# A change to a kernel

A Trainium2 kernel in Tile for eight cores. Each change is traced through the code before it is run; then its result is given, and at the end why.

## The inputs

From the reference program:

~~~python
D_MODEL = 1024
BATCH = 1
SEQ = 512
DEPTH = 1
MEM_LEN = 256
RMS_EPS = 1e-6
SB_HEADS = 16
SB_HEAD_DIM = 64
SB_WIDTH = SB_HEADS * SB_HEAD_DIM
SB_BLOCK = 128
CONV_WIDTH = D_MODEL
CONV_K = 3
IN_COLS = 3 * SB_WIDTH + 3 * CONV_WIDTH + 2 * D_MODEL
IN_SPLITS = (SB_WIDTH, 2 * SB_WIDTH, 3 * SB_WIDTH,
             3 * SB_WIDTH + CONV_WIDTH, 3 * SB_WIDTH + 2 * CONV_WIDTH, 3 * SB_WIDTH + 3 * CONV_WIDTH,
             3 * SB_WIDTH + 3 * CONV_WIDTH + D_MODEL)
XATTN_HEADS = 4
XATTN_HEAD_DIM = D_MODEL // XATTN_HEADS
PEER_HEADS = 8
PEER_N_KEYS = 128
PEER_N_EXPERTS = PEER_N_KEYS * PEER_N_KEYS
PEER_KEY_DIM = 256
PEER_HALF = PEER_KEY_DIM // 2
PEER_TOPK = 16
PEER_TOKEN_CHUNK = 128
kernel_name = "hybrid_sb_shortconv_xmem_peer"
_drawn_inputs = setup_float32
def setup_float32(seed: int = 0) -> dict:
    key = jax.random.key(0)
    ks = jax.random.split(key, 24)
    def w(k, shape, fan_in):
        return jax.random.normal(k, shape, jnp.float32) * (fan_in ** -0.5)
    def gain(k, shape):
        return 1.0 + 0.02 * jax.random.normal(k, shape, jnp.float32)
    L = DEPTH
    return {
        "x": jax.random.normal(ks[0], (BATCH, SEQ, D_MODEL), jnp.float32),
        "mem": jax.random.normal(ks[1], (BATCH, MEM_LEN, D_MODEL), jnp.float32),
        "norm_mix": gain(ks[2], (L, D_MODEL)),
        "w_in": w(ks[3], (L, D_MODEL, IN_COLS), D_MODEL),
        "conv_w": w(ks[4], (L, CONV_K, CONV_WIDTH), CONV_K),
        "w_branch_attn": w(ks[5], (L, SB_WIDTH, D_MODEL), SB_WIDTH),
        "w_branch_conv": w(ks[6], (L, CONV_WIDTH, D_MODEL), CONV_WIDTH),
        "w_out": w(ks[7], (L, D_MODEL, D_MODEL), D_MODEL),
        "norm_xattn": gain(ks[8], (L, D_MODEL)),
        "norm_mem": gain(ks[9], (L, D_MODEL)),
        "xattn_wq": w(ks[10], (L, D_MODEL, XATTN_HEADS * XATTN_HEAD_DIM), D_MODEL),
        "xattn_wk": w(ks[11], (L, D_MODEL, XATTN_HEADS * XATTN_HEAD_DIM), D_MODEL),
        "xattn_wv": w(ks[12], (L, D_MODEL, XATTN_HEADS * XATTN_HEAD_DIM), D_MODEL),
        "xattn_wo": w(ks[13], (L, XATTN_HEADS * XATTN_HEAD_DIM, D_MODEL), XATTN_HEADS * XATTN_HEAD_DIM),
        "norm_ffn": gain(ks[14], (L, D_MODEL)),
        "peer_w_query": w(ks[15], (L, D_MODEL, PEER_HEADS * PEER_KEY_DIM), D_MODEL),
        "peer_sub_keys": w(ks[16], (L, PEER_HEADS, 2, PEER_N_KEYS, PEER_HALF), PEER_HALF),
        "peer_u": w(ks[17], (L, PEER_N_EXPERTS, D_MODEL), D_MODEL),
        "peer_v": w(ks[18], (L, PEER_N_EXPERTS, D_MODEL), PEER_HEADS),
        "norm_final": gain(ks[19], (D_MODEL,)),
    }
def setup_float32(seed=0):
    import zlib
    import numpy as np
    out = dict(_drawn_inputs(seed))
    spreads = {}
    factors = {'norm_xattn': 8.0, 'norm_mem': 6.338, 'norm_final': 8.047, 'norm_ffn': 8.0}
    for name, (base, spread) in spreads.items():
        noise = np.random.default_rng([zlib.crc32(name.encode()), seed]).standard_normal(out[name].shape)
        drawn = base * np.exp(spread * noise) if base else spread * noise
        out[name] = __import__('jax').numpy.asarray(drawn.astype(out[name].dtype))
    for name, factor in factors.items():
        out[name] = (out[name] * factor).astype(out[name].dtype)
    return out
def setup_inputs():
    return {k: jnp.asarray(v).astype(jnp.bfloat16) for k, v in setup_float32(0).items()}
~~~

## The kernel

This version passes the check below. Parts that the changes do not touch are left out, as marked.

~~~python
import concourse.bass as bass
import concourse.tile as tile
from concourse import mybir
from concourse.kernels.custom_comms import mesh
F32 = mybir.dt.float32
F16 = mybir.dt.float16
BF = mybir.dt.bfloat16
I32 = mybir.dt.int32
ACT = mybir.ActivationFunctionType
ALU = mybir.AluOpType
AX = mybir.AxisListType
G = [list(range(8))]
ENG = mybir.EngineType
# ... lines 14 to 24 left out
def kernel(tc, ins, outs):
# ... lines 26 to 28 left out
    pe, dve, act, pool, sp = nc.tensor, nc.vector, nc.scalar, nc.gpsimd, nc.sync
    with tc.sbuf_pool(name="const", bufs=1) as cst, tc.sbuf_pool(name="wbig", bufs=9) as wbig:
        identh = cst.tile([128, 128], F16, name="identh")
        identb = cst.tile([128, 128], BF, name="identb")
        negtri = cst.tile([128, 128], F16, name="negtri")
        negone = cst.tile([128, 128], F16, name="negone")
        onesb = cst.tile([128, 128], BF, name="onesb")
        madd = cst.tile([128, 128], F16, name="madd")
        sel = cst.tile([128, 16], F16, name="sel")
        selK = cst.tile([128, 8, 128], F16, name="selK")
        selB = cst.tile([128, 8, 16], F32, name="selB")
        epst = cst.tile([128, 1], F32, name="epst")
        dve.memset(epst[:], 1e-6)
        dve.memset(identh[:], 0.0)
        pool.affine_select(out=identh[:], in_=identh[:], pattern=[[-1, 128]], compare_op=ALU.not_equal,
                           fill=1.0, base=0, channel_multiplier=1)
        dve.tensor_copy(identb[:], identh[:])
        dve.memset(negone[:], -1.0)
        dve.memset(onesb[:], 1.0)
        pool.affine_select(out=negtri[:], in_=negone[:], pattern=[[-1, 128]], compare_op=ALU.is_ge,
                           fill=0.0, base=0, channel_multiplier=1)
        dve.memset(madd[:], 0.0)
        pool.affine_select(out=madd[:], in_=madd[:], pattern=[[1, 128]], compare_op=ALU.is_gt,
                           fill=NEG, base=0, channel_multiplier=-1)
        with nc.allow_low_precision(reason="zeros and ones"):
            dve.tensor_reduce(out=sel[:], in_=identh[:].rearrange("p (r i) -> p i r", r=8), axis=AX.X, op=ALU.add)
        gain_rows = cst.tile([35, 128], BF, name="gain_rows")
        gains = cst.tile([128, 35], F32, name="gains")
        gmix, gxat, gffn, cw = (gains[:, 0:8], gains[:, 8:16], gains[:, 24:32], gains[:, 32:35])
        gfin = cst.tile([128, 128], BF, name="gfin")
        kv_all = cst.tile([128, 8, 2, 256], F16, name="kv_all")
        yg = cst.tile([128, 8, 4, 64], F16, name="yg")
        xoT = cst.tile([128, 8, 64], F32, name="xoT")
        h1 = cst.tile([128, 8, 64], F32, name="h1")
        h2 = cst.tile([128, 8, 64], F32, name="h2")
        h2h = cst.tile([128, 4, 8, 16], F16, name="h2h")
        keysT = cst.tile([128, 2, 128], BF, name="keysT")
        xg = cst.tile([128, 8, 8, 64], F16, name="xg")
        iota_key = cst.tile([128, 2, 128], I32, name="iota_key")
        iota_pq = cst.tile([128, 112], I32, name="iota_pq")
        iota16 = cst.tile([128, 2, 16, 16], F16, name="iota16")
        iotaR = cst.tile([128, 128, 8], F16, name="iotaR")
        def rstd_of(dst, src, parts):
            t = cst.tile([parts, src.shape[-1]], F32, name="rs_ln", tag="rs_ln", bufs=2)
            act.activation(t[:], src, ACT.Ln, bias=epst[0:parts], scale=1.0 / 1024)
            act.activation(dst, t[:], ACT.Exp, scale=-0.5)
# ... lines 75 to 83 stand in the diff
        wqry = cst.tile([128, 8, 256], BF, name="wqry")
        def peer(lp, psp, UT, ga, Gr):
            def xgk(k):
                return xg[:, :, k, :]
            def gav(e):
                return ga[e // 8][:, e % 8].rearrange("p (t r i) -> p r t i", t=4, r=8)
            qh = lp.tile([128, 2, 512], F16, name="qh")
            lstT = [lp.tile([48, 8, 2, 16], F16, name=f"lstT{p}") for p in range(2)]
            L = [lp.tile([128, 3, 2, 16], F16, name=f"L{p}") for p in range(2)]
            Gs = [lp.tile([128, 8, 16, 32], F16, name=f"Gs{p}") for p in range(2)]
            umm = {}
            def query(s):
                p = psp.tile([128, 8, 64], F32, name="mm", tag="mm", bufs=4)
                for k in range(8):
                    pe.matmul(p[:], lhsT=wqry[:, k, 128 * s:128 * s + 128], rhs=xgk(k), start=(k == 0), stop=(k == 7))
                src = p[:].rearrange("p r (t i) -> p r t i", t=4)
                dst = qh[:, s].rearrange("p (t r i) -> p r t i", t=4, r=8)
                if s:
                    dve.tensor_copy(dst, src)
# ... lines 103 to 109 stand in the diff
            def gelu(e):
                act.activation(gav(e), umm[e][:].rearrange("p r (t i) -> p r t i", t=4), ACT.Gelu_apprx_tanh)
            st = [{}, {}]
            def scores(p):
                sc = psp.tile([128, 2, 2, 128], F32, name="sc", tag="tk", bufs=2)
                for t in range(2):
                    for s in range(2):
                        pe.matmul(sc[:, t, s], lhsT=qh[:, s, 256 * p + 128 * t:256 * p + 128 * t + 128],
                                  rhs=keysT[:, s, :], start=True, stop=True)
                st[p]["sc"] = sc
            def tl(name, shape, dt):
                return lp.tile(shape, dt, name=name, tag=name, bufs=1)
            def topk(p):
                d = st[p]
                em = tl("em", [128, 2, 2, 128], I32)
                dve.scalar_tensor_tensor(out=em[:].rearrange("a t s n -> a t (s n)"),
                                         in0=d["sc"][:].bitcast(I32).rearrange("a t s n -> a t (s n)"), scalar=-128,
                                         in1=iota_key[:].rearrange("a s n -> a (s n)").unsqueeze(1).to_broadcast([128, 2, 256]),
# ... lines 128 to 139 left out
                for t in range(2):
                    dve.tensor_tensor(out=cd[:, t, 0:64].rearrange("a (b c) -> a b c", c=16),
                                      in0=tv[:, t, 0, 0:4].unsqueeze(2).to_broadcast([128, 4, 16]),
                                      in1=tv[:, t, 1, :].unsqueeze(1).to_broadcast([128, 4, 16]), op=ALU.add)
                    dve.tensor_tensor(out=cd[:, t, 64:112].rearrange("a (b c) -> a b c", c=4),
                                      in0=tv[:, t, 0, 4:16].unsqueeze(2).to_broadcast([128, 12, 4]),
                                      in1=tv[:, t, 1, 0:4].unsqueeze(1).to_broadcast([128, 12, 4]), op=ALU.add)
# ... lines 147 to 197 left out
            def send_lists(p):
                pl = psp.tile([48, 2, 128], F16, name="pl", tag="tk", bufs=2)
                for t in range(2):
                    pe.transpose(pl[:, t], st[p]["lst"][:, t].rearrange("p a b -> p (a b)"), identh[:])
                for t in range(2):
                    dve.tensor_copy(lstT[p][:, :, t, :], pl[:, t].rearrange("p (r i) -> p r i", r=8))
                mesh.tile_mesh_alltoall_device(tc, L[p][:], lstT[p][:], "R (q k) S t i -> S (R k) q t i", sizes={"k": 16},
                                               replica_groups=G, stream="g")
            AB = {}
            def onehot(c):
                A = lp.tile([128, 128, 8], F16, name="A", tag="A", bufs=2)
                B = lp.tile([128, 128, 8], F16, name="B", tag="B", bufs=2)
                Lf = L[c // 4][:].rearrange("p q t i -> p q (t i)")
                def bc(q):
                    return Lf[:, q, 8 * (c % 4):8 * (c % 4) + 8].unsqueeze(1).to_broadcast([128, 128, 8])
                dve.tensor_tensor(out=B[:], in0=iotaR[:], in1=bc(1), op=ALU.is_equal)
                dve.tensor_tensor(out=A[:], in0=iotaR[:], in1=bc(0), op=ALU.is_equal)
                dve.tensor_tensor(out=A[:], in0=A[:], in1=bc(2), op=ALU.mult)
                AB[c] = A, B
            def gmm(c):
                A, B = AB[c]
                for g in range(2):
                    p = psp.tile([128, 4, 128], F32, name="gp", tag="gp", bufs=2)
                    for l in range(4):
                        pe.matmul(p[:, l], lhsT=B[:, :, 4 * g + l], rhs=A[:, :, 4 * g + l], start=True, stop=True)
                    l0 = 8 * (c % 4) + 4 * g
                    act.copy(Gs[c // 4][:].rearrange("p s i l -> p l (s i)")[:, l0:l0 + 4, :], p[:])
            def send_g(p):
                mesh.tile_mesh_alltoall_device(tc, Gr[p][:], Gs[p][:], "R p S i l -> S p R i l", replica_groups=G, stream="g")
            def gamul(p, e):
                gv = ga[e // 8][:, e % 8, 256 * p:256 * p + 256].rearrange("p (t r i) -> p r t i", t=2, r=8)
                dve.tensor_tensor(out=gv, in0=gv, in1=Gr[p][:, :, e, :].rearrange("p r (t i) -> p r t i", t=2), op=ALU.mult)
            with tc.manual_schedule(engines={ENG.PE, ENG.Activation, ENG.DVE}):
                query(0)
                query(1)
                u_mm(0)
                scores(0)
                scores(1)
                topk(0)
# ... lines 237 to 260 stand in the diff
        def tail(lp, psp, ga):
            part = [lp.tile([128, 1024], F16, name="part", tag="part", bufs=2) for t in range(4)]
            rcv = [lp.tile([128, 1024], F16, name=f"rcv{t}") for t in range(4)]
            fg = [lp.tile([128, 8, 128], BF, name="fg", tag="fg", bufs=2) for t in range(4)]
            def v_half(t, hf):
                p = psp.tile([128, 512], F32, name="mm", tag="mm", bufs=4)
                for e in range(16):
                    pe.matmul(p[:], lhsT=ga[e // 8][:, e % 8, 128 * t:128 * t + 128],
                              rhs=vp[e // 4][:, e % 4, 512 * hf:512 * hf + 512], start=(e == 0), stop=(e == 15))
                if hf:
                    dve.tensor_copy(part[t][:, 512:1024], p[:])
                else:
                    act.copy(part[t][:, 0:512], p[:])
            def fin(t):
                p = psp.tile([128, 128], F32, name="fs", tag="tk", bufs=2)
                pe.matmul(p[:], lhsT=h2h[:, t].rearrange("p k i -> p (k i)"), rhs=identh[:], start=True, stop=False)
                for k in range(8):
                    pe.matmul(p[:], lhsT=selK[:, k, :], rhs=rcv[t][:, 128 * k:128 * k + 128], start=False, stop=(k == 7))
# ... lines 279 to 284 stand in the diff
                rstd_of(frs[:], pr[:], 128)
                fo = lp.tile([128, 128], BF, name="fo", tag="fo", bufs=2)
                dve.scalar_tensor_tensor(out=fo[:], in0=p[:], scalar=frs[:], in1=gfin[:], op0=ALU.mult, op1=ALU.mult)
                mesh.tile_mesh_allgather_device(tc, fg[t][:], fo[:], "R (k i) d -> S (R i) k d", sizes={"k": 8},
                                                replica_groups=G, stream="o")
                sp.dma_start(out=out[128 * t:128 * t + 128], in_=fg[t][:])
            with tc.manual_schedule(engines={ENG.PE, ENG.Activation, ENG.DVE}):
                explog()
# ... lines 293 to 305 stand in the diff
                sp.dma_start(out=t[:], in_=ins["x"][0, 128 * i:128 * i + 128])
                xt.append(t)
            for i, n in enumerate(["norm_mix", "norm_xattn", "norm_mem", "norm_ffn"]):
                sp.dma_start(out=gain_rows[8 * i:8 * i + 8], in_=ins[n][0].rearrange("(k p) -> k p", p=128))
            sp.dma_start(out=gain_rows[32:35], in_=ins["conv_w"][0, :, bass.ds(pid * 128, 128)])
            win = ins["w_in"][0].rearrange("(k p) n -> p k n", p=128)
            def wcol(name, off, width):
                t = ep.tile([128, 8, width], BF, name=name)
                sp.dma_start(out=t[:], in_=win[:, :, bass.ds(pid * width + off, width)])
# ... lines 315 to 318 left out
            w_g = wcol("w_g", 6144, 256)
# ... lines 320 to 322 left out
            mt = []
            for i in range(2):
                t = cst.tile([128, 1024], BF, name=f"mt{i}")
                sp.dma_start(out=t[:], in_=ins["mem"][0, 128 * i:128 * i + 128])
                mt.append(t)
            wk = cst.tile([128, 8, 128], BF, name="wk")
            wv = cst.tile([128, 8, 128], BF, name="wv")
            sp.dma_start(out=wk[:], in_=ins["xattn_wk"][0].rearrange("(p k) n -> p k n", k=8))
            sp.dma_start(out=wv[:], in_=ins["xattn_wv"][0].rearrange("(p k) n -> p k n", k=8))
            xo = cst.tile([64, 1024], BF, name="xo")
            for i in range(4):
                sp.dma_start(out=xo[16 * i:16 * i + 16], in_=ins["x"][0, bass.ds(pid * 16 + 128 * i, 16)])
            keys = cst.tile([128, 2, 128], BF, name="keys")
            sp.dma_start(out=keys[:], in_=ins["peer_sub_keys"][0, 0].rearrange("c n d -> n c d"))
# ... lines 337 to 349 stand in the diff
            xnT = ep.tile([128, 8, 512], F16, name="xnT")
            def norm_rows(tl, dst, g, strided, eng_i):
                ss = ep.tile([128, 1], F32, name="ss", tag="ss", bufs=4)
                rs = ep.tile([128, 1], F32, name="rs", tag="rs", bufs=4)
                junk = ep.tile([128, 1024], BF, name="junk", tag="junk", bufs=1)
                act.activation(junk[:], tl[:], ACT.Square, accum_out=ss[:])
                rstd_of(rs[:], ss[:], 128)
                xs = ep.tile([128, 1024], F16, name="xs", tag="xs", bufs=2)
                dve.tensor_scalar(out=xs[:], in0=tl[:], scalar1=rs[:], scalar2=None, op0=ALU.mult)
                tp = ps([128, 8, 128], F16)
                for k in range(8):
                    src = xs[:].rearrange("t (p k) -> t k p", k=8)[:, k] if strided else xs[:, 128 * k:128 * k + 128]
                    pe.transpose(tp[:, k], src, identh[:])
                dve.tensor_tensor(out=dst, in0=tp[:], in1=g.unsqueeze(2).to_broadcast([128, 8, 128]), op=ALU.mult)
            for i in range(4):
                norm_rows(xt[i], xnT[:, :, 128 * i:128 * i + 128], gmix, False, i)
            def proj(w, c0=0):
                p = ps([128, 512])
                for k in range(8):
                    pe.matmul(p[:], lhsT=w[:, k, c0:c0 + 128], rhs=xnT[:, k, :], start=(k == 0), stop=(k == 7))
                return p
            qz = [ep.tile([128, 512], F16, name=f"qz{h}") for h in range(2)]
            kT = ep.tile([128, 512], F16, name="kT")
            vz = [ep.tile([128, 4, 128], F16, name=f"vz{h}") for h in range(2)]
            for h in range(2):
                pool.memset(qz[h][:], 0.0)
# ... lines 376 to 382 left out
                      allow_small_or_imprecise_dtypes=True)
            pool.iota(iotaR[:], pattern=[[1, 128], [0, 8]], base=0, channel_multiplier=0,
                      allow_small_or_imprecise_dtypes=True)
            for k in range(8):
                pool.tensor_copy(selK[:, k, 16 * k:16 * k + 16], sel[:])
            pool.tensor_copy(selB[:], sel[:].unsqueeze(1).to_broadcast([128, 8, 16]))
            a2a1 = ep.tile([128, 8, 4, 64], F16, name="a2a1")
            def a1(item):
                return a2a1[:, :, item, :].rearrange("p s (t i) -> p t s i", t=4)
# ... lines 392 to 417 stand in the diff
                pk = proj(w_k)
                dve.tensor_copy(kT[:], pk[:])
                pv = ps([128, 4, 128])
                for j in range(4):
                    for k in range(8):
                        pe.matmul(pv[:, j], lhsT=xnT[:, k, 128 * j:128 * j + 128], rhs=w_v[:, k, :],
# ... lines 424 to 436 stand in the diff
                    dve.tensor_scalar(out=eg[b][:], in0=eg[b][:], scalar1=1.0, scalar2=None, op0=ALU.add)
                    with nc.allow_low_precision(reason="gate"):
                        dve.reciprocal(a1(2 + b), tsi(eg[b][:]))
                pcx = proj(w_cx)
                cx = ep.tile([128, 512], F32, name="cx", tag="f5", bufs=6)
                act.copy(cx[:], pcx[:])
                weights(3)
                weights(2)
                pcc = proj(w_cc)
                u = ep.tile([128, 514], F32, name="u")
                dve.memset(u[:, 0:2], 0.0)
                dve.tensor_tensor(out=u[:, 2:514], in0=pcc[:], in1=cx[:], op=ALU.mult)
                weights(1)
                weights(0)
                t1 = ep.tile([128, 512], F32, name="t1", tag="f5", bufs=6)
                dve.tensor_scalar(out=t1[:], in0=u[:, 0:512], scalar1=cw[:, 0:1], scalar2=None, op0=ALU.mult)
                dve.scalar_tensor_tensor(out=t1[:], in0=u[:, 1:513], scalar=cw[:, 1:2], in1=t1[:], op0=ALU.mult, op1=ALU.add)
                dve.scalar_tensor_tensor(out=t1[:], in0=u[:, 2:514], scalar=cw[:, 2:3], in1=t1[:], op0=ALU.mult, op1=ALU.add)
                pcb = proj(w_cb)
                dve.tensor_tensor(out=a1(1), in0=tsi(pcb[:]), in1=tsi(t1[:]), op=ALU.mult)
                py = ps([128, 512])
                for j in range(4):
# ... lines 459 to 492 stand in the diff
                    tc.psum_pool(name="ps_m", bufs=1, reuse_waits="tile") as psp:
                def ps(shape, dt=F32):
# ... lines 495 to 504 stand in the diff
                        tp = psp.tile([128, 8, 128], BF, name="tp", tag="tp", bufs=3)
# ... lines 506 to 577 stand in the diff
                with tc.sbuf_pool(name="late", bufs=1, reuse_waits="tile") as lp:
                    peer(lp, psl, UT, ga, Gr)
        with tc.psum_pool(name="ps_t", bufs=1, reuse_waits="tile") as psl:
            with tc.sbuf_pool(name="tail", bufs=1, reuse_waits="tile") as lp:
                tail(lp, psl, ga)
~~~

## The check

Each version is built for the chip and then run in the instruction-level simulator with its race detector on. The run must end, and the outputs must be finite and agree with the reference within bounds. A version can fail by a data race, a semaphore race, a deadlock, NaN or inf, wrong values, a read of memory that it has not written, or a refusal by the build. The simulator fills memory that was never written with NaN and refuses most reads of bytes that still belong to an earlier tile. Tile gives a tile its slot at its first write; tiles of one tag take their slots in the order in which the code first writes them, while other ready work may be reordered; a deadlock over slots is found when the kernel is built.

## Change 1, to the kernel above

~~~diff
--- before.py
+++ after.py
@@ -75,9 +75,20 @@
         def explog():
             tc.keep_in_program_order(act.preload_act_table_set("natural_log_exp_and_others"))
         explog()
+        SYNC = mybir.DependencyInfo(mybir.DependencyClass.Sync, mybir.DependencyReason.DATA)
+        chain = []
+        gate = []
+        def chained(dma):
+            if len(chain) >= 3:
+                tc.add_manual_dep(dma.ins, chain[-3].ins.name, SYNC, reason="shallow load queue")
+            while gate:
+                tc.add_manual_dep(dma.ins, gate.pop().ins.name, SYNC, reason="exchange first")
+            chain.append(dma)
         def wload(src, name):
             t = wbig.tile([128, 4, 1024], BF, name=name, tag="w8")
-            sp.dma_start(out=t[:], in_=src.rearrange("(k p) n -> p k n", p=128))
+            v = src.rearrange("(k p) n -> p k n", p=128)
+            for hf in range(2):
+                chained(sp.dma_start(out=t[:, 2 * hf:2 * hf + 2], in_=v[:, 2 * hf:2 * hf + 2]))
             return t
         def wload2(w, name):
             return [wload(w[0, 512 * i:512 * i + 512], name + str(i)) for i in range(2)]
@@ -103,7 +114,10 @@
                 else:
                     act.copy(dst, src)
             def u_mm(e):
-                p = psp.tile([128, 8, 64], F32, name="mm", tag="mm", bufs=4)
+                if e in (4, 5):
+                    p = psp.tile([128, 8, 64], F32, name="gp", tag="gp", bufs=2)
+                else:
+                    p = psp.tile([128, 8, 64], F32, name="mm", tag="mm", bufs=4)
                 for k in range(8):
                     pe.matmul(p[:], lhsT=UT[:, e, k, :], rhs=xgk(k), start=(k == 0), stop=(k == 7))
                 umm[e] = p
@@ -237,24 +251,27 @@
                 gexp(0)
                 lists(0)
                 topk(1)
-                for e in range(1, 4):
+                for e in range(1, 16):
+                    for g in {6: (0,), 7: (1,), 8: (2,), 9: (3,), 10: (4, 5, 6)}.get(e, (e - 4,) if e > 10 else ()):
+                        gelu(g)
                     u_mm(e)
-                for e in range(16):
-                    if e == 1:
+                    if e == 5:
                         send_lists(0)
-                    if e == 4:
+                    if e == 9:
                         gexp(1)
                         lists(1)
-                    if e == 6:
                         send_lists(1)
-                    gelu(e)
-                    if e + 4 < 16:
-                        u_mm(e + 4)
-                    if e >= 7 and e - 7 < 8:
-                        onehot(e - 7)
-                        gmm(e - 7)
-                        if (e - 7) % 4 == 3:
-                            send_g((e - 7) // 4)
+                    if e >= 10:
+                        onehot(e - 10)
+                        gmm(e - 10)
+                        if e == 13:
+                            send_g(0)
+                for c in (6, 7):
+                    gelu(2 * c)
+                    gelu(2 * c + 1)
+                    onehot(c)
+                    gmm(c)
+                send_g(1)
                 for p in range(2):
                     for e in range(16):
                         gamul(p, e)
@@ -279,6 +296,8 @@
                 fj = lp.tile([128, 128], F32, name="fj", tag="fj", bufs=2)
                 ss = lp.tile([128, 1], F32, name="ss", tag="ss", bufs=2)
                 act.activation(fj[:], p[:], ACT.Square, accum_out=ss[:])
+                return p, ss
+            def fin2(t, p, ss):
                 pr = psp.tile([128, 1], F32, name="fr", tag="gp", bufs=2)
                 pe.matmul(pr[:], lhsT=selB[:].rearrange("p k i -> p (k i)"), rhs=ss[:], start=True, stop=True)
                 frs = lp.tile([128, 1], F32, name="frs", tag="frs", bufs=2)
@@ -293,13 +312,15 @@
                 for t in range(4):
                     v_half(t, 0)
                     if t:
-                        fin(t - 1)
+                        f = fin(t - 1)
                     v_half(t, 1)
+                    if t:
+                        fin2(t - 1, *f)
                     mesh.tile_mesh_alltoall_device(tc, rcv[t][:], part[t][:], "R (S i) d -> S (R i) d", replica_groups=G)
-                fin(3)
-        with tc.sbuf_pool(name="early", bufs=1) as ep, tc.psum_pool(name="ps_e", bufs=8) as psp:
+                fin2(3, *fin(3))
+        with tc.sbuf_pool(name="early", bufs=1) as ep, tc.psum_pool(name="ps_e", bufs=1) as psp:
             def ps(shape, dt=F32):
-                return psp.tile(shape, dt, name="ps", tag="ps")
+                return psp.tile(shape, dt, name="ps", tag="ps", bufs=3)
             xt = []
             for i in range(4):
                 t = ep.tile([128, 1024], BF, name=f"xt{i}", tag="xt", bufs=4)
@@ -337,13 +358,6 @@
             wba = wload2(ins["w_branch_attn"], "wba")
             wbc = wload2(ins["w_branch_conv"], "wbc")
             wout = wload2(ins["w_out"], "wout")
-            wq = wload2(ins["xattn_wq"], "wq")
-            wo = wload2(ins["xattn_wo"], "wo")
-            up = [wload(ins["peer_u"][0, 512 * i:512 * i + 512], f"u{i}") for i in range(4)]
-            sp.dma_start(out=wqry[:], in_=ins["peer_w_query"][0].rearrange("(k p) n -> p k n", p=128))
-            sp.dma_start(out=gfin[:], in_=ins["norm_final"][:].rearrange("(k d) -> k d", k=8).unsqueeze(1)
-                         .to_broadcast([8, 16, 128]))
-            vp = [wload(ins["peer_v"][0, 512 * i:512 * i + 512], f"v{i}") for i in range(4)]
             tg = ps([128, 35], BF)
             pe.transpose(tg[:], gain_rows[:], identb[0:35, 0:35])
             dve.tensor_copy(gains[:], tg[:])
@@ -392,26 +406,32 @@
             def tsi(ap):
                 return ap.rearrange("p (t s i) -> p t s i", t=4, s=8)
             spt, wt, eg = {}, {}, {}
-            def zmm(j, h, last):
-                n = 512 - 128 * j
-                z = ps([128, 512])
-                pe.matmul(z[:, 0:n], lhsT=kT[:, 128 * j:128 * j + 128], rhs=qz[h][:, 128 * j:512], start=True, stop=False)
-                pe.matmul(z[:, 0:128], lhsT=identh[:], rhs=madd[:], start=False, stop=last)
-                return z, n
+            zb = [psp.tile([128, 512], F32, name=f"z{i}") for i in range(5)]
+            zs = {}
+            for h in range(2):
+                zs[0, h] = zb[h][:, 0:512]
+                zs[1, h] = zb[2 + h][:, 0:384]
+                zs[3, h] = zb[2 + h][:, 384:512]
+                zs[2, h] = zb[4][:, 256 * h:256 * h + 256]
+            def zmm(j, h, first):
+                z = zs[j, h]
+                pe.matmul(z, lhsT=kT[:, 128 * j:128 * j + 128], rhs=qz[h][:, 128 * j:512], start=first, stop=False,
+                          skip_group_check=True)
+                pe.matmul(z[:, 0:128], lhsT=identh[:], rhs=madd[:], start=False, stop=True, skip_group_check=True)
             def softplus(j):
                 for h in range(2):
-                    z, n = zmm(j, h, True)
-                    spt[j, h] = ep.tile([128, n], F16, name=f"sp{j}{h}")
-                    act.activation(spt[j, h][:], z[:, 0:n], ACT.Softplus)
+                    spt[j, h] = ep.tile([128, 512 - 128 * j], F16, name=f"sp{j}{h}")
+                    act.activation(spt[j, h][:], zs[j, h], ACT.Softplus)
             def weights(j):
                 for h in range(2):
-                    z, n = zmm(j, h, False)
+                    z = zs[j, h]
                     for jj in range(3, j, -1):
-                        pe.matmul(z[:, 128 * (jj - j):n], lhsT=negone[:], rhs=spt[jj, h][:], start=False, stop=False)
-                    pe.matmul(z[:, 0:n], lhsT=negtri[:], rhs=spt[j, h][:], start=False, stop=True)
-                    wt[j, h] = ep.tile([128, n], F16, name=f"w{j}{h}")
-                    act.activation(wt[j, h][:], z[:, 0:n], ACT.Exp)
-            with tc.manual_schedule(engines={ENG.PE, ENG.Activation}):
+                        pe.matmul(z[:, 128 * (jj - j):], lhsT=negone[:], rhs=spt[jj, h][:], start=False, stop=False,
+                                  skip_group_check=True)
+                    pe.matmul(z, lhsT=negtri[:], rhs=spt[j, h][:], start=False, stop=True, skip_group_check=True)
+                    wt[j, h] = ep.tile([128, 512 - 128 * j], F16, name=f"w{j}{h}")
+                    act.activation(wt[j, h][:], z, ACT.Exp)
+            with tc.manual_schedule(engines={ENG.PE, ENG.Activation, ENG.DVE}):
                 pq = proj(w_q)
                 for h in range(2):
                     act.mul(qz[h][64 * h:64 * h + 64], pq[64 * h:64 * h + 64], 0.125)
@@ -424,13 +444,17 @@
                                   start=(k == 0), stop=(k == 7))
                 for h in range(2):
                     dve.tensor_copy(vz[h][:, :, 64 * h:64 * h + 64], pv[:, :, 64 * h:64 * h + 64])
-                softplus(3)
-                softplus(2)
-                pg = [proj(w_g, 0), None]
-                softplus(1)
-                softplus(0)
+                for h in range(2):
+                    zmm(1, h, True)
+                    zmm(3, h, False)
+                for h in range(2):
+                    zmm(2, h, h == 0)
+                for h in range(2):
+                    zmm(0, h, True)
+                for j in (3, 2, 1, 0):
+                    softplus(j)
                 explog()
-                pg[1] = proj(w_g, 128)
+                pg = [proj(w_g, 128 * b) for b in range(2)]
                 for b in range(2):
                     eg[b] = ep.tile([128, 512], F32, name="eg", tag="f5", bufs=6)
                     act.activation(eg[b][:], pg[b][:], ACT.Exp, scale=-1.0)
@@ -459,34 +483,41 @@
                     for h in range(2):
                         pe.matmul(py[:, 128 * j:512], lhsT=vz[h][:, j, :], rhs=wt[j, h][:], start=(j == 0 and h == 0),
                                   stop=(j == 3 and h == 1))
-                dve.tensor_copy(a1(0), tsi(py[:]))
-            mesh.tile_mesh_alltoall_device(tc, yg[:], a2a1[:], "R p S q l -> S p R q l", replica_groups=G)
-            mnT = cst.tile([128, 8, 256], F16, name="mnT")
-            gm = cst.tile([128, 8], F32, name="gm")
-            gmem_r = cst.tile([128, 8], BF, name="gmem_r")
-            sp.dma_start(out=gmem_r[:], in_=ins["norm_mem"][0].rearrange("(p k) -> p k", k=8))
-            dve.tensor_copy(gm[:], gmem_r[:])
-            for i in range(2):
-                norm_rows(mt[i], mnT[:, :, 128 * i:128 * i + 128], gm[:], True, i)
-            kv = cst.tile([128, 2, 256], F16, name="kv")
-            pkm = ps([128, 256])
-            for k in range(8):
-                pe.matmul(pkm[:], lhsT=wk[:, k, :], rhs=mnT[:, k, :], start=(k == 0), stop=(k == 7))
-            act.copy(kv[:, 0, :], pkm[:])
-            pvm = ps([128, 2, 128])
-            for m in range(2):
+                gate.append(dve.tensor_copy(a1(0), tsi(py[:])))
+                mesh.tile_mesh_alltoall_device(tc, yg[:], a2a1[:], "R p S q l -> S p R q l", replica_groups=G)
+                wq = wload2(ins["xattn_wq"], "wq")
+                px = ps([128, 8, 64], BF)
                 for k in range(8):
-                    pe.matmul(pvm[:, m], lhsT=mnT[:, k, 128 * m:128 * m + 128], rhs=wv[:, k, :], start=(k == 0), stop=(k == 7))
-            act.copy(kv[:, 1, :].rearrange("p (m c) -> p m c", m=2), pvm[:])
-            mesh.tile_mesh_allgather_device(tc, kv_all[:], kv[:], "R p a f -> S p R a f", replica_groups=G, stream="kv")
-            px = ps([128, 8, 64], BF)
-            for k in range(8):
-                pe.transpose(px[:, k], xo[:, 128 * k:128 * k + 128], identb[0:64, 0:64])
-            act.copy(xoT[:], px[:])
-            pkk = ps([128, 2, 128], BF)
-            for c in range(2):
-                pe.transpose(pkk[:, c], keys[:, c], identb[:])
-            act.copy(keysT[:], pkk[:])
+                    pe.transpose(px[:, k], xo[:, 128 * k:128 * k + 128], identb[0:64, 0:64])
+                act.copy(xoT[:], px[:])
+                pkk = ps([128, 2, 128], BF)
+                for c in range(2):
+                    pe.transpose(pkk[:, c], keys[:, c], identb[:])
+                act.copy(keysT[:], pkk[:])
+                mnT = cst.tile([128, 8, 256], F16, name="mnT")
+                gm = cst.tile([128, 8], F32, name="gm")
+                gmem_r = cst.tile([128, 8], BF, name="gmem_r")
+                sp.dma_start(out=gmem_r[:], in_=ins["norm_mem"][0].rearrange("(p k) -> p k", k=8))
+                dve.tensor_copy(gm[:], gmem_r[:])
+                for i in range(2):
+                    norm_rows(mt[i], mnT[:, :, 128 * i:128 * i + 128], gm[:], True, i)
+                kv = cst.tile([128, 2, 256], F16, name="kv")
+                pkm = ps([128, 256])
+                for k in range(8):
+                    pe.matmul(pkm[:], lhsT=wk[:, k, :], rhs=mnT[:, k, :], start=(k == 0), stop=(k == 7))
+                act.copy(kv[:, 0, :], pkm[:])
+                pvm = ps([128, 2, 128])
+                for m in range(2):
+                    for k in range(8):
+                        pe.matmul(pvm[:, m], lhsT=mnT[:, k, 128 * m:128 * m + 128], rhs=wv[:, k, :], start=(k == 0), stop=(k == 7))
+                last_kv = act.copy(kv[:, 1, :].rearrange("p (m c) -> p m c", m=2), pvm[:])
+                mesh.tile_mesh_allgather_device(tc, kv_all[:], kv[:], "R p a f -> S p R a f", replica_groups=G, stream="kv")
+                gate.append(last_kv)
+                wo = wload2(ins["xattn_wo"], "wo")
+                up = [wload(ins["peer_u"][0, 512 * i:512 * i + 512], f"u{i}") for i in range(3)]
+                sp.dma_start(out=wqry[:], in_=ins["peer_w_query"][0].rearrange("(k p) n -> p k n", p=128))
+                sp.dma_start(out=gfin[:], in_=ins["norm_final"][:].rearrange("(k d) -> k d", k=8).unsqueeze(1)
+                             .to_broadcast([8, 16, 128]))
         with tc.sbuf_pool(name="ut", bufs=1, reuse_waits="tile") as utp:
             UT = utp.tile([128, 16, 8, 128], BF, name="UT")
             with tc.sbuf_pool(name="mid", bufs=1, reuse_waits="tile") as mp, \
@@ -495,10 +526,11 @@
                     return psp.tile(shape, dt, name="ps", tag="ps", bufs=5)
                 def dense(w, rhs_of):
                     p = ps([128, 8, 64])
-                    for n in range(8):
-                        for k in range(8):
-                            pe.matmul(p[:, n], lhsT=w[k // 4][:, k % 4, 128 * n:128 * n + 128], rhs=rhs_of(k),
-                                      start=(k == 0), stop=(k == 7))
+                    for kh in range(2):
+                        for n in range(8):
+                            for k in range(4 * kh, 4 * kh + 4):
+                                pe.matmul(p[:, n], lhsT=w[kh][:, k % 4, 128 * n:128 * n + 128], rhs=rhs_of(k),
+                                          start=(n == 0 and k == 0), stop=(k == 7), skip_group_check=True)
                     return p
                 def utrans(*es):
                     for e in es:
@@ -506,72 +538,94 @@
                         for k in range(8):
                             pe.transpose(tp[:, k], up[e // 4][:, e % 4, 128 * k:128 * k + 128], identb[:])
                         (act.copy if e % 2 else dve.tensor_copy)(UT[:, e], tp[:])
-                gat = yg[:, :, 2:4, :]
-                pa = dense(wba, lambda k: yg[:, k, 0, :])
-                pc = dense(wbc, lambda k: yg[:, k, 1, :])
-                ma = mp.tile([128, 8, 64], F32, name="ma", tag="f5", bufs=5)
-                mc = mp.tile([128, 8, 64], F32, name="mc", tag="f5", bufs=5)
-                mg = mp.tile([128, 8, 64], F16, name="mg")
-                dve.tensor_tensor(out=ma[:].rearrange("p (r b) l -> p r b l", b=2), in0=pa[:].rearrange("p (r b) l -> p r b l", b=2), in1=gat[:, 0:4], op=ALU.mult)
-                dve.tensor_tensor(out=mc[:].rearrange("p (r b) l -> p r b l", b=2), in0=pc[:].rearrange("p (r b) l -> p r b l", b=2), in1=gat[:, 4:8], op=ALU.mult)
-                dve.tensor_tensor(out=mg[:], in0=ma[:], in1=mc[:], op=ALU.add)
-                po = dense(wout, lambda k: mg[:, k, :])
-                dve.tensor_tensor(out=h1[:], in0=po[:], in1=xoT[:], op=ALU.add)
-                def norm_cols(h, g, dst):
+                def rows(hf):
+                    return slice(4 * hf, 4 * hf + 4)
+                def norm_cols(h, g, dst, between):
                     sq = mp.tile([128, 8, 64], BF, name="sq", tag="sq", bufs=2)
-                    act.activation(sq[:], h[:], ACT.Square)
                     hg = mp.tile([128, 8, 64], F32, name="hg", tag="f5", bufs=5)
-                    dve.tensor_tensor(out=hg[:], in0=h[:], in1=g.unsqueeze(2).to_broadcast([128, 8, 64]), op=ALU.mult)
                     p = ps([128, 64])
-                    for k in range(8):
-                        pe.matmul(p[:], lhsT=onesb[:], rhs=sq[:, k, :], start=(k == 0), stop=(k == 7))
+                    for hf in range(2):
+                        between(hf)
+                        act.activation(sq[:, rows(hf)], h[:, rows(hf)], ACT.Square)
+                        for k in range(4 * hf, 4 * hf + 4):
+                            pe.matmul(p[:], lhsT=onesb[:], rhs=sq[:, k, :], start=(k == 0), stop=(k == 7))
+                    for hf in range(2):
+                        dve.tensor_tensor(out=hg[:, rows(hf)], in0=h[:, rows(hf)],
+                                          in1=g[:, rows(hf)].unsqueeze(2).to_broadcast([128, 4, 64]), op=ALU.mult)
                     rs = mp.tile([128, 64], F32, name="rsc", tag="rsc", bufs=2)
                     rstd_of(rs[:], p[:], 128)
-                    dve.tensor_tensor(out=dst, in0=hg[:], in1=rs[:].unsqueeze(1).to_broadcast([128, 8, 64]), op=ALU.mult)
-                xn2 = mp.tile([128, 8, 64], F16, name="xn2")
-                norm_cols(h1, gxat, xn2[:])
-                pq2 = dense(wq, lambda k: xn2[:, k, :])
-                qx = mp.tile([128, 8, 64], F16, name="qx")
-                act.mul(qx[:], pq2[:], 1.0 / 16)
-                psc = ps([128, 2, 256])
-                for h in range(4):
-                    hh, j = h // 2, h % 2
-                    for kk in range(2):
-                        pe.matmul(psc[64 * hh:64 * hh + 64, j], lhsT=qx[:, 2 * h + kk, :], rhs=kv_all[:, 2 * h + kk, 0, :],
-                                  start=(kk == 0), stop=(kk == 1))
-                nmx = mp.tile([128, 2], F32, name="nmx")
-                dve.tensor_reduce(out=nmx[:], in_=psc[:], axis=AX.X, op=ALU.max, negate=True)
-                pr = mp.tile([128, 2, 256], F32, name="pr", tag="f5", bufs=5)
-                zs = mp.tile([128, 2], F32, name="zs")
-                for j in range(2):
-                    act.activation(pr[:, j], psc[:, j], ACT.Exp, bias=nmx[:, j:j + 1], accum_out=zs[:, j:j + 1])
-                rz = mp.tile([128, 2], F32, name="rz")
-                dve.reciprocal(rz[:], zs[:])
-                prh = mp.tile([128, 2, 256], F16, name="prh")
-                for j in range(2):
-                    dve.tensor_scalar(out=prh[:, j], in0=pr[:, j], scalar1=rz[:, j:j + 1], scalar2=None, op0=ALU.mult)
-                ppt = ps([128, 4, 128], F16)
-                for j in range(2):
-                    for m in range(2):
-                        pe.transpose(ppt[:, 2 * j + m], prh[:, j, 128 * m:128 * m + 128], identh[:])
-                pT = mp.tile([128, 4, 128], F16, name="pT")
-                dve.tensor_copy(pT[:], ppt[:])
-                pox = ps([128, 8, 64])
-                for h in range(4):
-                    hh, j = h // 2, h % 2
-                    for d in range(2):
+                    last = None
+                    for hf in range(2):
+                        last = dve.tensor_tensor(out=dst[:, rows(hf)], in0=hg[:, rows(hf)],
+                                                 in1=rs[:].unsqueeze(1).to_broadcast([128, 4, 64]), op=ALU.mult)
+                    return last
+                gat = yg[:, :, 2:4, :]
+                def rb(ap):
+                    return ap.rearrange("p (r b) l -> p r b l", b=2)
+                with tc.manual_schedule(engines={ENG.PE, ENG.Activation, ENG.DVE}):
+                    pa = dense(wba, lambda k: yg[:, k, 0, :])
+                    pc = dense(wbc, lambda k: yg[:, k, 1, :])
+                    ma = mp.tile([128, 8, 64], F32, name="ma", tag="f5", bufs=5)
+                    mc = mp.tile([128, 8, 64], F32, name="mc", tag="f5", bufs=5)
+                    mg = mp.tile([128, 8, 64], F16, name="mg")
+                    dve.tensor_tensor(out=rb(ma[:]), in0=rb(pa[:]), in1=gat[:, 0:4], op=ALU.mult)
+                    for hf in range(2):
+                        dve.tensor_tensor(out=rb(mc[:, rows(hf)]), in0=rb(pc[:, rows(hf)]), in1=gat[:, 4 + 2 * hf:6 + 2 * hf],
+                                          op=ALU.mult)
+                        dve.tensor_tensor(out=mg[:, rows(hf)], in0=ma[:, rows(hf)], in1=mc[:, rows(hf)], op=ALU.add)
+                    po = dense(wout, lambda k: mg[:, k, :])
+                    def mk_h1(hf):
+                        dve.tensor_tensor(out=h1[:, rows(hf)], in0=po[:, rows(hf)], in1=xoT[:, rows(hf)], op=ALU.add)
+                    xn2 = mp.tile([128, 8, 64], F16, name="xn2")
+                    norm_cols(h1, gxat, xn2, mk_h1)
+                    pq2 = dense(wq, lambda k: xn2[:, k, :])
+                    qx = mp.tile([128, 8, 64], F16, name="qx")
+                    act.mul(qx[:, 0:4], pq2[:, 0:4], 1.0 / 16)
+                    dve.tensor_scalar(out=qx[:, 4:8], in0=pq2[:, 4:8], scalar1=1.0 / 16, scalar2=None, op0=ALU.mult)
+                    psc = [ps([128, 256]) for j in range(2)]
+                    for h in range(4):
+                        hh, j = h % 2, h // 2
+                        for kk in range(2):
+                            pe.matmul(psc[j][64 * hh:64 * hh + 64, :], lhsT=qx[:, 2 * h + kk, :],
+                                      rhs=kv_all[:, 2 * h + kk, 0, :], start=(kk == 0), stop=(kk == 1))
+                    nmx = mp.tile([128, 2], F32, name="nmx")
+                    pr = mp.tile([128, 2, 256], F32, name="pr", tag="f5", bufs=5)
+                    zsum = mp.tile([128, 2], F32, name="zsum")
+                    rz = mp.tile([128, 2], F32, name="rz")
+                    prh = mp.tile([128, 2, 256], F16, name="prh")
+                    ppt = ps([128, 4, 128], F16)
+                    pT = mp.tile([128, 4, 128], F16, name="pT")
+                    for j in range(2):
+                        dve.tensor_reduce(out=nmx[:, j:j + 1], in_=psc[j][:], axis=AX.X, op=ALU.max, negate=True)
+                        act.activation(pr[:, j], psc[j][:], ACT.Exp, bias=nmx[:, j:j + 1], accum_out=zsum[:, j:j + 1])
+                    utrans(0, 1, 2)
+                    for j in range(2):
+                        dve.reciprocal(rz[:, j:j + 1], zsum[:, j:j + 1])
+                        dve.tensor_scalar(out=prh[:, j], in0=pr[:, j], scalar1=rz[:, j:j + 1], scalar2=None, op0=ALU.mult)
                         for m in range(2):
-                            pe.matmul(pox[:, 2 * h + d], lhsT=kv_all[:, 2 * h + d, 1, 128 * m:128 * m + 128],
-                                      rhs=pT[:, 2 * j + m, 64 * hh:64 * hh + 64], start=(m == 0), stop=(m == 1))
-                ox = mp.tile([128, 8, 64], F16, name="ox")
-                act.copy(ox[:], pox[:])
-                pw = dense(wo, lambda k: ox[:, k, :])
-                dve.tensor_tensor(out=h2[:], in0=pw[:], in1=h1[:], op=ALU.add)
-                xn3 = mp.tile([128, 8, 64], F16, name="xn3")
-                norm_cols(h2, gffn, xn3[:])
-                act.copy(h2h[:].rearrange("p t k i -> p k t i"), h2[:].rearrange("p k (t i) -> p k t i", t=4))
-                mesh.tile_mesh_allgather_device(tc, xg[:], xn3[:], "R p k l -> S p R k l", replica_groups=G)
-                utrans(*range(16))
+                            pe.transpose(ppt[:, 2 * j + m], prh[:, j, 128 * m:128 * m + 128], identh[:])
+                        dve.tensor_copy(pT[:, 2 * j:2 * j + 2], ppt[:, 2 * j:2 * j + 2])
+                    pox = ps([128, 8, 64])
+                    for h in range(4):
+                        hh, j = h % 2, h // 2
+                        for d in range(2):
+                            for m in range(2):
+                                pe.matmul(pox[:, 2 * h + d], lhsT=kv_all[:, 2 * h + d, 1, 128 * m:128 * m + 128],
+                                          rhs=pT[:, 2 * j + m, 64 * hh:64 * hh + 64], start=(m == 0), stop=(m == 1))
+                    ox = mp.tile([128, 8, 64], F16, name="ox")
+                    act.copy(ox[:, 0:4], pox[:, 0:4])
+                    dve.tensor_copy(ox[:, 4:8], pox[:, 4:8])
+                    pw = dense(wo, lambda k: ox[:, k, :])
+                    def mk_h2(hf):
+                        dve.tensor_tensor(out=h2[:, rows(hf)], in0=pw[:, rows(hf)], in1=h1[:, rows(hf)], op=ALU.add)
+                    xn3 = mp.tile([128, 8, 64], F16, name="xn3")
+                    gate.append(norm_cols(h2, gffn, xn3, mk_h2))
+                    up.append(wload(ins["peer_u"][0, 1536:2048], "u3"))
+                    vp = [wload(ins["peer_v"][0, 512 * i:512 * i + 512], f"v{i}") for i in range(4)]
+                    mesh.tile_mesh_allgather_device(tc, xg[:], xn3[:], "R p k l -> S p R k l", replica_groups=G)
+                    utrans(3, 4, 5, 6, 7, 8, 9, 10, 11)
+                    act.copy(h2h[:].rearrange("p t k i -> p k t i"), h2[:].rearrange("p k (t i) -> p k t i", t=4))
+                    utrans(12, 13, 14, 15)
             ga = [wbig.tile([128, 8, 512], F16, name=f"ga{i}", tag="w8") for i in range(2)]
             Gr = [wbig.tile([128, 8, 16, 32], F16, name=f"Gr{i}", tag="w8") for i in range(2)]
             with tc.psum_pool(name="ps_l", bufs=1, reuse_waits="tile") as psl:
~~~

### Trace

1. Hunks in order.
- `chained` and `wload`: each weight load becomes two DMAs with a manual edge to the load three back, plus `gate` edges. Tag `w8`, 9 slots.
- `u_mm`: experts 4 and 5 move from tag `mm` to tag `gp`.
- The peer loop is reordered: `gelu`, `u_mm`, list exchanges, `onehot`/`gmm`.
- `fin` is split into `fin` and `fin2`.
- Early PSUM goes from 8 `ps` slots to 3 `ps` plus five `z` tiles, and scores are computed once.
- The loads of wq, wo, u, wqry, gfin and v move later.
- DVE joins the manual order; the memory branch is moved inside it.
- `dense` is split by `kh`; `norm_cols` works by halves; attention in the middle part uses two `psc` tiles; `utrans` is spread out.

2. Shared score banks. `zb` is five [128,512] F32 tiles, 2048 bytes each, one bank each. With `bufs=3` for `ps`, that is 5 + 3 = 8 banks, exactly full.
Does sharing a bank destroy a sum? Bank `zb[2+h]`: `zmm(1, h, True)` starts and clears the whole bank's bits, writes columns 0:384, then adds `madd` to 0:128. `zmm(3, h, False)` writes 384:512 where bits are clear, so it overwrites, then adds `madd`. Bank 4: h=0 starts, writes 0:256 and adds `madd`; h=1, without start, overwrites 256:512. `zb[0]` and `zb[1]` each start once. The Trainium skill's PSUM page states this rule: `first_mm` clears the bank's bits, and a later matmul without it overwrites where the bit is clear. No second start falls in any of the five banks.

3. Accumulation in `weights` after the softplus reads. Widths: for j=1, jj=3 writes `z[:, 256:]`, 128 columns, against `spt[3]` of 128; jj=2 writes `z[:, 128:]`, 256 columns, against `spt[2]` of 256. For j=0, jj=1 takes 384 of 512. All agree. Bits are set over each range, so `start=False` adds to score plus mask, the value formerly recomputed.
Can PE write a bank that ACT still reads? All `softplus` reads precede `weights(3)` in program order, and Tile serializes two engines in one bank of a tensor. `weights(1)` writing `zb[2+h]` waits likewise for the Exp of `weights(3)`. The order is closed by tracked dependencies.

4. Three `ps` slots under manual order. pq, pk and pv fill them and are each drained before the next need. `pg` then holds two; pcx takes the third. pcc needs a slot, and the Exp reads of pg precede `weights(3)` and pcc in program order. py, px, pkk, the two `tp`, pkm and pvm each have their reader before a third successor. Tag f5 has eg twice, cx and t1 against six buffers. Some lines of the early part, ahead of this region, are left out; the printed ones form no cycle.

5. Load chain and slots. First writes run wba0, wba1, wbc0, wbc1, wout0, wout1, wq0, wq1, wo0: nine slots. wo1 takes a slot freed by pa, u0 another from pa, u1 and u2 those of wbc, u3 and v0 those of wout, v1 and v2 those of wq, v3 that of wo0.
Can a gate close a cycle? wq0 waits on `dve.tensor_copy(a1(0), ...)`, which reads only early data. wo0 waits on `last_kv`; its inputs are `mt`, `wv` and `gmem_r`, none of them chained. `gmem_r` sits after wq on SP in code, and wq's gate is only the attention result, which needs no `gmem_r`. u3 waits on the last product of `xn3`, which needs wq and wo, both earlier in the chain. `chain[-3]` always points backwards. The graph has no backward edge.

6. Does early `utrans(0, 1, 2)` hang PE? It reads only `up[0]`, whose slot comes from pa, earlier on PE. `utrans(3..11)` needs `up[0]` to `up[2]`; `utrans(12..15)` needs `up[3]`, appended before and gated on an earlier DVE instruction. `tp` has three buffers and each copy follows its transposes. All sixteen UT slices are written: 0–2, 3–11, 12–15. `vp` is assigned before `tail` is called.

7. `dense`. The bank is [128,8,64] F32 = 2048 bytes. Start occurs only at n=0, k=0. For n=1..7, k=0 overwrites clear bits, then k=1..3 add; for kh=1 all eight column groups add, using `w[1][:, k % 4]`. The clear precedes every write because matmuls complete in program order by the Trainium skill's TensorE page. The result is the same sum in another order.

8. `norm_cols` by halves. `between(0)` writes rows 0:4 of h1, Square reads them, four matmuls run with start at k=0; then rows 4:8 continue to k=7 in the same bank. `hg` reads both halves later, and `dst[:, rows(hf)]` covers all of xn2 or xn3. `mg`: `rb(mc[:, rows(hf)])` is [128,2,2,64] and `gat[:, 4 + 2 * hf:6 + 2 * hf]` is the same shape, r from 2·hf. Each DVE operation here has at most one PSUM tensor input (po with xoT, pw with h1, pc with gat).

9. Attention in the middle part. `hh, j = h % 2, h // 2` is used by both `psc` and `pox`, so head 1 sits in rows 64:128 of tile 0 and is read back at `pT[:, 2 * j + m, 64 * hh:...]`. Heads 0 and 1 start in different quadrants of one bank, so neither clears the other. The j=1 transposes into ppt share a bank with the DVE copy of the j=0 half; the tile's bank dependency orders them. ACT and DVE both read pq2 and pox: a collision by the skill's PSUM page if concurrent, but Tile serializes two engines in one bank.
`ps` slots here, five: pa, pc, po, p, pq2, then psc0 over pa, psc1 over pc, ppt over po, pox over p, pw over pq2, the last norm over psc0. Each predecessor's last reader is earlier. Tag f5: ma, mc, hg, pr, hg, five of five.

10. Peer PSUM slots. `mm`: query 0, query 1, u0, u1; u2 and u3 reuse the query slots, already copied out. e=4 and 5 take both `gp` banks. e=6: gelu(0), then u6; e=9: gelu(3), then u9; live are u6..u9 and gp 4, 5. e=10: gelu(4), gelu(5), gelu(6), then u10 and `gmm(0)` on two freed gp banks. e=13: gelu(9), u13, `gmm(3)`, `send_g(0)`. e=15: gelu(11), u15, `gmm(5)`; then c=6 runs gelu 12 and 13, c=7 runs 14 and 15. Every gelu runs once before `gamul`, and c covers 0..7. No slot waits on a later instruction.
`send_lists(0)` still precedes `lists(1)`, so the single-buffer lists keep their order, and stream "g" keeps lists 0, lists 1, G 0, G 1. At the first ga writes, v0–v3 hold four of the nine slots and u0–u3 have had their last reads in `utrans`; ga0, ga1, Gr0 and Gr1 use released slots.

11. `fin` split. `p` (tag tk, two) and `ss` live across `v_half(t, 1)` and are consumed in the same trip by `fin2(t - 1, *f)`. The collective order is unchanged: gather t-1 before exchange t. `fin2(3, *fin(3))` handles the last. `frs`, `fo` and `pr` are made inside `fin2`. Nothing that is read is left unwritten.

12. Forecast. Lines left out cover parts of topk, lists and the early loads, and the verdict does not lean on them. The riskiest new access is the bank shared by z1 and z3, read by softplus and then accumulated again; it is closed by the single `zmm(1, h, True)` start issued before `zmm(3, h, False)` and by the bank-level ordering. The next is the gated load chain, whose edges all point backwards. No fault was found, so a pass is expected.

Verdict before the run: it passes the check (chance of passing: 85 in 100).

### Result

The version passed the check.

## Why change 1 passed

A near version deadlocked:

~~~text
concourse.bass_interp.DeadlockException: Deadlock detected!
Tile mm_1558 (needed by I-1559, InstMatmult from kernel.py::122) is waiting for a slot of tag 'mm' (without tag= or offset=, a tile's tag is its name) of pool 'ps_l' (bufs=4); all of that tag's slots are held by mm_1487, mm_1497, mm_1507, mm_1517.
Tile B_1622 (needed by I-1623, InstTensorTensor from kernel.py::227) is waiting for a slot of tag 'B' (without tag= or offset=, a tile's tag is its name) of pool 'late' (bufs=2); all of that tag's slots are held by B_1568, B_1595.
If the tiles on a line above must be live at the same time, raise bufs= for their tag or give some of them another tag.
[cut]
~~~

From that version to this one:

~~~diff
--- before.py
+++ after.py
@@ -253,6 +253,6 @@
                 topk(1)
                 for e in range(1, 16):
-                    if e >= 6:
-                        gelu(e - 6)
+                    for g in {6: (0,), 7: (1,), 8: (2,), 9: (3,), 10: (4, 5, 6)}.get(e, (e - 4,) if e > 10 else ()):
+                        gelu(g)
                     u_mm(e)
                     if e == 5:
@@ -268,7 +268,6 @@
                             send_g(0)
                 for c in (6, 7):
-                    gelu(c + 4)
-                    gelu(c + 6)
-                    gelu(c + 8)
+                    gelu(2 * c)
+                    gelu(2 * c + 1)
                     onehot(c)
                     gmm(c)
~~~

The easiest place to break is the peer loop's PSUM rotation. `u_mm` puts experts 4 and 5 in tag "gp" (2 bufs) and the rest in "mm" (4 bufs), while PE, ACT and DVE run in manual order. A bank returns only after its `gelu`, so each `gelu` must stand on ACT ahead of anything that waits on the PE work needing that bank.

By e=9, u6 to u9 hold all four "mm" slots and u4, u5 both "gp" slots. The tuple `10: (4, 5, 6)` runs three gelus before `u_mm(10)`: 6 frees an "mm" slot, and 4 and 5 free the "gp" pair for `gmm(0)`. From e=11, `gelu(e - 4)` frees one slot per trip.

The near version had `gelu(e - 6)`: at e=10 only gelu(0) to gelu(4) had run, so u10 found "mm" full. The message's line 122 is the matmul in `u_mm`, so by this order u10 is `mm_1558`, with u6 to u9 the four holders named. PE stops before `gmm(0)`, so `gmm(0)`'s ACT copies, which precede gelu(6), never run. DVE goes on through onehot(0) and onehot(1), and onehot(2) lacks a B slot, which is the message's second line (line 227 is the B compare in `onehot`). The slot rule comes from the message; the order comes from the code.

On a chip. No chip run of this version is shown, and a pass in the simulator leaves that open.

The trace in hindsight. The forecast was right. Step 10 decided it: its slot walk recounts correctly, with 0 to 3 freed by e=9, 4, 5 and 6 at e=10, 7 to 11 by e=15, and 12 to 15 afterwards.

No step that the verdict rests on is false. Step 7's "in another order" is loose: for each n the products are still added from k=0 to k=7, and only the interleaving of the column groups changes.

Step 12 ranks the z1 and z3 bank as riskiest; the near run shows that the "mm"/"gp" rotation was the place that did break. The pass settles, for the simulator, the shared score banks of steps 2 and 3 and the load chain of step 5. Step 4 met left-out lines and said so.

To carry over. When tiles of one tag are spread over two tags and the engines run in manual order, list the slot holders at each allocation and check that the freeing read precedes, on its own engine, every instruction that depends on that allocation.
